# A change to a kernel

A Trainium2 kernel in raw Bass. Each change is traced through the code before it is run; then its result is given, and at the end why.

## The inputs

From the reference program:

~~~python
D_MODEL = 2048
BATCH = 1
SEQ = 256
DEPTH = 1
DEC_BATCH = 1
DEC_SEQ = 64
PAST_LEN = 512
CHUNK = 64
D_MIX = D_MODEL
GM_WIDTH = D_MIX // 2
GM_HEADS = 8
GM_HEAD_DIM = GM_WIDTH // GM_HEADS
GM_CHUNK = 128
M_WIDTH = D_MIX - GM_WIDTH
M_HEAD_DIM = 64
M_HEADS = M_WIDTH // M_HEAD_DIM
M_GROUPS = 4
M_STATE = 128
M_CONV = 4
CONV_DIM = M_WIDTH + 2 * M_GROUPS * M_STATE
SSD_CHUNK = CHUNK
IN_DIM = 2 * GM_WIDTH + M_WIDTH + CONV_DIM + M_HEADS
SPLITS = (GM_WIDTH, 2 * GM_WIDTH, 2 * GM_WIDTH + M_WIDTH, 2 * GM_WIDTH + M_WIDTH + CONV_DIM)
N_EGROUPS = 4
EXPERTS_PER_GROUP = 4
N_EXPERTS = N_EGROUPS * EXPERTS_PER_GROUP
TOP_K_INNER = 2
D_EXPERT = 512
N_MOD = 6
EPS = 1e-6
kernel_name = "hymba_gmlp_ssd_hmoe_stream_step"
~~~

The reference program's inputs, by name, type and shape:

~~~text
x_prompt: float32 [1, 256, 2048]
x_sample: float32 [1, 64, 2048]
state_ssm: float32 [1, 1, 16, 64, 128]
state_conv: float32 [1, 1, 3, 2048]
c_prompt: float32 [1, 2048]
c_sample: float32 [1, 2048]
norm1_g: float32 [1, 2048]
norm2_g: float32 [1, 2048]
w_ada: float32 [1, 2048, 12288]
b_ada: float32 [1, 12288]
w_in: float32 [1, 2048, 5136]
gm_ln_g: float32 [1, 1024]
gm_ln_b: float32 [1, 1024]
gm_w_s: float32 [1, 8, 128, 128]
gm_b_s: float32 [1, 8, 128]
conv_w: float32 [1, 4, 2048]
conv_b: float32 [1, 2048]
dt_bias: float32 [1, 16]
a_log: float32 [1, 16]
d_skip: float32 [1, 16]
mnorm_g: float32 [1, 1024]
w_out: float32 [1, 2048, 2048]
w_router_group: float32 [1, 2048, 4]
b_router_group: float32 [1, 4]
w_router_expert: float32 [1, 2048, 16]
b_router_expert: float32 [1, 16]
w_gate: float32 [1, 16, 2048, 512]
w_up: float32 [1, 16, 2048, 512]
w_down: float32 [1, 16, 512, 2048]
final_norm_g: float32 [2048]
~~~

## The kernel

This version passes the check below. Parts that the changes do not touch are left out, as marked.

~~~python
from contextlib import ExitStack
import concourse.bass as bass
from concourse import mybir
from concourse.alu_op_type import AluOpType as ALU
F32 = mybir.dt.float32
I32 = mybir.dt.int32
U32 = mybir.dt.uint32
ACT = mybir.ActivationFunctionType
AX = mybir.AxisListType
P = 128
D = 2048
KT = D // P
SEQ, DEC = 256, 64
TOK = SEQ + DEC
NT = [128, 128, 64]
OFF = [0, 128, 256]
STREAM = [0, 0, 1]
# ... lines 18 to 25 left out
N = 512
HALF = N // 2
FE = 512
NE = 16
# ... lines 30 to 36 stand in the diff
        self.i = self.per = self.base = None
    def loop(self, i, per):
        self.i, self.per, self.base = i, per, self.n
    def end(self, rounds):
        assert self.n == self.base + self.per, (self.n - self.base)
        self.n = self.base + self.per * rounds
        self.i = None
# ... lines 44 to 47 left out
def trunk(nc, x_prompt, x_sample, state_ssm, state_conv, c_prompt, c_sample, norm1_g, norm2_g, w_ada, b_ada,
# ... lines 49 to 52 left out
    with ctx:
        def sem(name):
            return ctx.enter_context(nc.semaphore(name))
        TOTAL = 53200
        arena = ctx.enter_context(nc.sbuf_tensor("arena", [P, TOTAL], F32))
        ptr = [0]
        def at(off, *dims):
            size = 1
            for d in dims:
                size *= d
            assert off + size <= TOTAL
            v = arena[:, off:off + size]
            if len(dims) == 2:
                v = v.rearrange("p (a b) -> p a b", a=dims[0])
            if len(dims) == 3:
                v = v.rearrange("p (a b c) -> p a b c", a=dims[0], b=dims[1])
            return v
        def take(*dims):
            size = 1
            for d in dims:
                size *= d
            off = ptr[0]
            ptr[0] += size
            return at(off, *dims)
        SLOT = 4096
        W0, W1, A0, A1, E0, E1 = range(6)
        ptr[0] = 4 * SLOT
        ident, upper, after, before, ones, iota = (take(P) for _ in range(6))
        cT = take(KT, 32)
        craw = take(2, KT)
        modrow = take(2, N)
        wdt = take(KT, HEADS)
        wr = take(KT, 20)
# ... lines 86 to 90 left out
        bada = take(6, KT)
        gn = take(2, KT)
        modp = take(2, 2, KT)
        modq = take(4, 2, KT)
# ... lines 95 to 98 left out
        st = take(96)
# ... lines 100 to 105 left out
        SA = R1 + 6144
# ... lines 107 to 111 left out
        MX = SA + 4608
        mixT = at(MX, 16, TOK)
        csto = at(MX, D)
        HT = MX + 5120
        hT = at(HT, KT, TOK)
# ... lines 117 to 127 left out
        WT = at(TE + 4096, 8, P)
        END = TE + 5120
# ... lines 130 to 138 stand in the diff
        slot_off = [0, SLOT, 2 * SLOT, 3 * SLOT, EB, EB + SLOT]
        slots_ada = [at(o, 2, D) for o in slot_off]
        slots_w = [at(o, 8, N) for o in slot_off]
        yrow = at(0, 6, D)
        Xe, XeT, Ye = at(HT, D), at(HT + 2048, KT, P), at(HT + 4096, D)
# ... lines 144 to 147 left out
        top1, top2, mask, gsel, prod = (take(3, NE) for _ in range(5))
        pay = take(3, COLS, 4)
        lg = take(3, 20)
# ... lines 151 to 163 stand in the diff
        slot_in = [sem(f"slot{k}_in") for k in range(6)]
        slot_used = [sem(f"slot{k}_used") for k in range(6)]
        x_in = [sem(f"x{j}_in") for j in range(3)]
        cond_in, rows_in, gmraw_in, straw_in, small_in = map(sem, ("cond_in", "rows_in", "gmraw_in", "straw_in", "small_in"))
        consts, pe_consts, cT_clear, cT_ready = map(sem, ("consts", "pe_consts", "cT_clear", "cT_ready"))
# ... lines 169 to 175 stand in the diff
        sa_x, sa_s, xs_out, scm_out, xdt_ready = map(sem, ("sa_x", "sa_s", "xs_out", "scm_out", "xdt_ready"))
        ta_ready, seg, e_out, m_ready, ydiag, yoff, y_read = map(
            sem, ("ta_ready", "seg", "e_out", "m_ready", "ydiag", "yoff", "y_read"))
# ... lines 179 to 181 left out
        lng_in, v_out, v_cen, v_sq, v_var, v_std, vn_ready, gmv_stored = map(
            sem, ("lng_in", "v_out", "v_cen", "v_sq", "v_var", "v_std", "vn_ready", "gmv_stored"))
# ... lines 184 to 192 stand in the diff
            sem, ("Pm_ready", "info", "idx_ready", "Xe_in", "XTp", "XeT_v", "XeT_s"))
        sil_out, hid_ready, HTp, hidT_ready, Ye_v, Ye_s, iout_ready, scattered, routed = map(
# ... lines 195 to 203 stand in the diff
                 2: ["sa0"], 3: ["sb0"], 4: ["sc0"], 5: ["sd0"], 7: ["se0"], 8: ["sf0", "sa1"],
                 9: ["sb1"], 10: ["sc1"], 11: ["sd1"], 12: ["se1"], 13: ["sf1", "sa2"],
                 14: ["sb2"], 15: ["sc2"], 16: ["sd2"], 17: ["se2"], 18: ["sf2", "mf", "ln"], 19: ["so"],
# ... lines 207 to 212 stand in the diff
        def _(sp):
# ... lines 214 to 216 left out
            def ada(slot, m, k):
                sp.dma_start(slots_ada[slot], w_ada_v[:, 2 * k:2 * k + 2, bass.ds(m * D, D)]).then_inc(slot_in[slot], 16)
# ... lines 219 to 270 left out
            sp.wait_ge(gmv_stored, 16)
            def expert(e, i):
# ... lines 273 to 278 stand in the diff
                    else:
                        w = w_gate if kind == "g" else w_up
                        src = w[0, bass.ds(e, 1)].rearrange("e (p t) n -> p (e t) n", t=KT)[:, 8 * half:8 * half + 8, :]
                        dst = slots_w[s]
# ... lines 283 to 287 left out
            passes = sp.value_load(nit[0:1, 0:1].bitcast(I32), min_val=1, max_val=PASSES)
# ... lines 289 to 293 left out
            ye_rows = ye_d.rearrange("(r h) (k n) -> r h k n", h=2, k=2)
            for j in range(3):
                for c in range(2):
# ... lines 297 to 303 stand in the diff
                sp.wait_ge(out_ready, j + 1)
                sp.dma_start(dst, x1[0:n, j, :]).then_inc(stored, 16)
            sp.wait_ge(stored, 48)
        @block.gpsimd
        def _(pool):
# ... lines 309 to 332 left out
            pool.dma_start(wdt, w_in[0].rearrange("(p t) n -> p t n", t=KT)[:, :, DT0:DT0 + HEADS]).then_inc(small_in, 16)
            pool.dma_start(wrg, w_router_group[0].rearrange("(p t) n -> p t n", t=KT)).then_inc(small_in, 16)
# ... lines 335 to 342 stand in the diff
                    pool.wait_ge(xin_out, 8 * i + (k + 2))
                    pool.tensor_copy(cst[:, bass.ds(c, 1), 0:3], xin[:, bass.ds(c, 1), SEQ:SEQ + 3])
                    pool.tensor_copy(cst[:, bass.ds(c, 1), 3:6], xin[:, bass.ds(c, 1), CW - 3:CW]).then_inc(raw_saved, 1)
# ... lines 346 to 353 stand in the diff
            pool.dma_start(lng[:, 0, :], gm_ln_g[0].partition_broadcast(P)).then_inc(lng_in, 16)
# ... lines 355 to 368 left out
            pool.wait_ge(slot_used[W1], 14)
            pool.wait_ge(gm_ready, 6)
# ... lines 371 to 419 stand in the diff
                act.activation(cT[:, :, b], craw[:, b, :], ACT.Silu).then_inc(cT_ready, 1)
            for j in range(3):
# ... lines 422 to 426 left out
                    act.wait_ge(ssq, j)
# ... lines 428 to 451 stand in the diff
                    if c == 0:
# ... lines 453 to 541 left out
            for n in range(4, 10):
                for quarter in range(4):
                    if quarter == 3:
# ... lines 545 to 565 stand in the diff
                    act.activation(h2T[:, 4 * q:4 * q + 4, OFF[j]:OFF[j] + NT[j]],
                                   PB[k % 4][:, :].rearrange("p (c l) -> p c l", c=4)[:, :, 0:NT[j]], ACT.Copy).then_inc(h2T_s, 1)
            act.wait_ge(gexp_in, 1)
            act.activation(gw, gw, ACT.Exp).then_inc(gexp, 1)
# ... lines 570 to 586 stand in the diff
                    i = NE * p + e
                    act.wait_ge(slot_used[E1], i + 1)
# ... lines 589 to 601 left out
        def _(pe):
            mm, tr = nc.tensor.matmul, nc.tensor.transpose
            def arrived(slot, uses):
                pe.wait_ge(slot_in[slot], 16 * uses)
            def ada(slot, t0):
                for t in (t0, t0 + 1):
                    for j in range(4):
                        last = mm(PB[7][32 * j:32 * j + 32, :], lhsT=cT[:, t, :], rhs=slots_ada[slot][:, t - t0, j * N:j * N + N],
                                  start=(t == 0), stop=(t == KT - 1))
                last.then_inc(slot_used[slot], 1)
            def tiles(banks, xT_, t, w, start, stop):
                for j in range(2):
                    mm(banks[j][:, :], lhsT=xT_[:, t, OFF[j]:OFF[j] + P], rhs=w, start=start, stop=stop)
                for k in range(2):
                    last = mm(banks[2][DEC * k:DEC * k + DEC, 0:HALF], lhsT=xT_[:, t, SEQ:TOK], rhs=w[:, HALF * k:HALF * k + HALF],
# ... lines 617 to 627 stand in the diff
                    if t == 0:
                        pe.wait_ge(xn, j + 1)
                    if t >= 4 and j == 0:
                        pe.wait_ge((hT_v, hT_s)[t % 2], (t - 4) // 2 + 1)
# ... lines 632 to 637 stand in the diff
            tr(PB[0][:, P:P + 16], rows16[0:16, :], ident[0:16, 0:16]).then_inc(rowsT, 1)
# ... lines 639 to 645 left out
            pe.wait_ge(hT_s, 7)
            for c in range(8):
# ... lines 648 to 654 stand in the diff
                for c in range(2):
                    pe.wait_ge(xin_out, 8 * i + (4 * c + 1))
                    if c == 0:
# ... lines 658 to 663 stand in the diff
                                          start=(half == 0 and t == 0), stop=(half == 1 and t == 7))
                        last.then_inc(slot_used[slot], 1)
# ... lines 666 to 817 left out
            with pe.Fori(0, 2) as i:
                for c, (sa, sb, na, nb) in enumerate(((A0, A1, 21, 21), (W0, W1, 15, 15))):
                    pe.wait_ge(outp_read, 6 * i + (3 * c + 1))
                    for half, slot, uses in ((0, sa, na), (1, sb, nb)):
                        arrived(slot, i + uses)
                        if half == 1 or c == 1:
                            pe.wait_ge(gT_out, 6)
# ... lines 825 to 850 stand in the diff
                    mm(PB[6][:, 16 * j:16 * j + 16], lhsT=before if k == j else ones, rhs=mask[:, k, :], start=(k == 0), stop=(k == j))
# ... lines 852 to 859 stand in the diff
                    last = mm(PB[7][:, 0:4], lhsT=Pm[:, j, :], rhs=pay[:, j, bass.ds(e, 1), :] if not isinstance(e, int) else pay[:, j, e, :],
                              start=(j == 0), stop=(j == 2))
                last.then_inc(info, 1)
# ... lines 863 to 869 left out
            def expert(i, few):
# ... lines 871 to 886 left out
# ... lines 887 to 892 stand in the diff
                for slot, t0 in ((W0, 0), (W1, 2)):
                    arrived(slot, i + 17)
                    for t in range(t0, t0 + 2):
                        for c in range(4):
# ... lines 897 to 901 left out
                            else:
                                last = mm(PB[2 + c // 2 + 2 * (c % 2)][:, :], lhsT=hidT[:, P * t:P * t + P], rhs=w,
                                          start=(t == 0), stop=(t == 3))
# ... lines 905 to 914 stand in the diff
# ... lines 915 to 920 left out
        def _(dve):
            V = nc.vector
            step = Steps(dve, dve_step)
            def col(k, n=1, r=P):
                return st[0:r, k:k + n]
# ... lines 926 to 945 left out
            for k in range(2):
                dve.wait_ge(gmT, k + 1)
                V.tensor_tensor(WT[:, 4 * k:4 * k + 4, :], PB[1 + k][:, :].rearrange("p (h t) -> p h t", h=4),
                                upper.unsqueeze(1).to_broadcast([P, 4, P]), ALU.mult).then_inc(gm_out_v, 1)
# ... lines 950 to 967 stand in the diff
                    t = bass.ds(8 * i + k, 1)
# ... lines 969 to 1116 left out
            for n in range(4, 10):
                for quarter in range(4):
# ... lines 1119 to 1131 stand in the diff
                        n = NT[j]
                        cols = bass.ds(1024 * i + N * c, N)
# ... lines 1134 to 1136 left out
                        else:
                            for h in range(2):
                                q = slice(DEC * h, DEC * h + DEC)
                                last = V.tensor_tensor(tmp[0:n, HALF * h:HALF * h + HALF], PB[4 * c + j][q, 0:HALF],
# ... lines 1141 to 1186 stand in the diff
# ... lines 1187 to 1220 left out
            def c16(a):
                return a.to_broadcast([P, 3, NE])
# ... lines 1223 to 1252 stand in the diff
                V.scalar_tensor_tensor(slotno, fold, small[:, one(i)], iota, ALU.mult, ALU.add).then_inc(slotno_ready, 1)
                dve.wait_ge(slotno_ready, i + 1)
                for j in range(3):
                    last = V.tensor_scalar(Pm[:, j, :], slotno, rk[:, j, one(i)], None, ALU.is_equal)
# ... lines 1257 to 1298 stand in the diff
                V.tensor_tensor(x1[0:n, j, :], x1[0:n, j, :], r0, ALU.add).then_inc(xf_ready, 1)
# ... lines 1300 to 1328 left out
~~~

## The check

Each version is built for the chip and then run in the instruction-level simulator with its race detector on. The run must end, and the outputs must be finite and agree with the reference within bounds. A version can fail by a data race, a semaphore race, a deadlock, NaN or inf, wrong values, a read of memory that it has not written, or a refusal by the build. The simulator fills memory that was never written with NaN and refuses most reads of bytes that still belong to an earlier tile.

## Change 1, to the kernel above

~~~diff
--- before.py
+++ after.py
@@ -30,7 +30,7 @@
 EPS = 1e-6
 OOB = 4096
 PASSES = 3
-COLS = PASSES * NE + 2
+COLS = PASSES * NE + 3
 class Steps:
     def __init__(self, eng, sem):
         self.eng, self.sem, self.n = eng, sem, 0
@@ -130,9 +130,10 @@
         stout = at(SA, 16, P)
         x1 = at(R1, 3, D)
         g1b = at(SA, 2, D)
-        h2p = at(SA, 2, D)
+        sq4 = at(SA + 4096, N)
         h2T = mixT
         s2b, a2b = at(HT, 2, D), at(HT + 4096, 2, D)
+        h2p = [at(SA, D), at(SA + 2048, D), at(SLOT, D)]
         tmp = modrow[:, 0, :]
         EB = VB
         assert EB + 2 * SLOT == END
@@ -151,13 +152,13 @@
         gw, goh, eoh1, eoh2, ein, eq, w4 = (take(3, 4) for _ in range(7))
         rt = take(3, 8)
         rk = take(3, COLS)
-        gtab, itab, iin, iout, nit, tokm = take(COLS), take(COLS), take(1), take(2), take(2), take(3)
+        gtab, itab, iin, iout, nit, tokm = take(COLS), take(COLS), take(1), take(1), take(2), take(3)
         small, small_pe = take(COLS), take(COLS)
-        in_add, out_add, half_add = take(COLS), take(COLS), take(COLS)
+        out_mul, out_add = take(COLS), take(COLS)
         hi, fold = take(1), take(P)
         assert ptr[0] <= MX, ptr[0]
         PB = [ctx.enter_context(nc.psum_tensor(f"bank{i}", [P, N], F32)) for i in range(8)]
-        mod_d = nc.dram_tensor("mod_rows", (6, 2, D), F32).ap()
+        mod_d = nc.dram_tensor("mod_rows", (4, 2, D), F32).ap()
         modf_d = nc.dram_tensor("mod_final", (4, 2, D), F32).ap()
         h2_d = nc.dram_tensor("h2_rows", (TOK, D), F32).ap()
         ye_d = nc.dram_tensor("expert_rows", (4 * TOK, D // 2), F32).ap()
@@ -169,7 +170,8 @@
         ssq, var, std, xn = map(sem, ("ssq", "var", "std", "xn"))
         xT, hT_v, hT_s = map(sem, ("xT", "hT_v", "hT_s"))
         rowsT, rows_out, gmT, gm_out_v, stTp, st_out = map(sem, ("rowsT", "rows_out", "gmT", "gm_out_v", "stTp", "st_out"))
-        modrow_out, mod_stored, modp_in, h1_ready = map(sem, ("modrow_out", "mod_stored", "modp_in", "h1_ready"))
+        modrow_out, mod_stored, modT, mod_ready, h1_v, h1_s = map(
+            sem, ("modrow_out", "mod_stored", "modT", "mod_ready", "h1_v", "h1_s"))
         xin_out, raw_saved, conv_acc, conv_silu, pads = map(sem, ("xin_out", "raw_saved", "conv_acc", "conv_silu", "pads"))
         dtp, dt_read, adt_ready, cum, cum_out, spe = map(sem, ("dtp", "dt_read", "adt_ready", "cum", "cum_out", "spe"))
         cs_t, cs_out, cs_stored = map(sem, ("cs_t", "cs_out", "cs_stored"))
@@ -184,9 +186,10 @@
         mixp, mix_read, u_out, gm_ready, gT, gT_out = map(sem, ("mixp", "mix_read", "u_out", "gm_ready", "gT", "gT_out"))
         modq_in, modf_ready, modf_stored, g1_in, s2_in, xr_in = map(
             sem, ("modq_in", "modf_ready", "modf_stored", "g1_in", "s2_in", "xr_in"))
-        outp_read, x1_ready, ssq2, var2, std2, h2_ready, h2_stored = map(
-            sem, ("outp_read", "x1_ready", "ssq2", "var2", "std2", "h2_ready", "h2_stored"))
-        h2Tp, h2T_v, h2T_s, lgp, lg_read = map(sem, ("h2Tp", "h2T_v", "h2T_s", "lgp", "lg_read"))
+        outp_read, x1_ready, ssq2, var2, std2, rstd2, h2_ready, h2_sample, tab_clear = map(
+            sem, ("outp_read", "x1_ready", "ssq2", "var2", "std2", "rstd2", "h2_ready", "h2_sample", "tab_clear"))
+        h2_stored = [sem(f"h2_stored{j}") for j in range(3)]
+        h2Tp, h2T_v, h2T_s, lgp = map(sem, ("h2Tp", "h2T_v", "h2T_s", "lgp"))
         gexp, gexp_in, mask_ready, rankp, tables, xf_ready = map(
             sem, ("gexp", "gexp_in", "mask_ready", "rankp", "tables", "xf_ready"))
         Pm_ready, info, idx_ready, Xe_in, XTp, XeT_v, XeT_s = map(
@@ -195,9 +198,8 @@
             sem, ("sil_out", "hid_ready", "HTp", "hidT_ready", "Ye_v", "Ye_s", "iout_ready", "scattered", "routed"))
         tail_in, fsq, fvar, fstd, out_ready, stored = map(
             sem, ("tail_in", "fsq", "fvar", "fstd", "out_ready", "stored"))
-        yrow_in = [sem(f"yrow{j}_in") for j in range(3)]
-        a_ready, dt_abs, Xe_clear, gather_due, scatter_due, Ye_free = map(
-            sem, ("a_ready", "dt_abs", "Xe_clear", "gather_due", "scatter_due", "Ye_free"))
+        a_ready, dt_abs, Xe_clear, indirect_due, Ye_free = map(
+            sem, ("a_ready", "dt_abs", "Xe_clear", "indirect_due", "Ye_free"))
         dve_step, pool_step, iota_int, slotno_ready = map(sem, ("dve_step", "pool_step", "iota_int", "slotno_ready"))
         block = ctx.enter_context(nc.Block())
         HOOKS = {0: ["cs"], 1: ["cum"],
@@ -207,6 +209,8 @@
                  20: ["gm0"], 21: ["gm1"], 22: ["gm2"], 23: ["gu0"]}
         def pos(c):
             return 4 * (3 - c // 4) + c % 4
+        def by_t(a, out=False):
+            return a.rearrange("q (t p) -> q p t" if out else "q (p t) -> q p t", t=KT)
         def col_of(n):
             return XBC0 + 3 * N - N * n
         @block.sync
@@ -273,6 +277,9 @@
                 for s, kind, half in order:
                     if not isinstance(i, int) or before_moe[s]:
                         sp.wait_ge(slot_used[s], i + before_moe[s])
+                    if isinstance(i, int) and s == W1:
+                        sp.wait_ge(h2_stored[2], 16)
+                        sp.wait_ge(h2Tp, 12)
                     if kind == "d":
                         src = w_down[0, bass.ds(e, 1)].rearrange("e (t p) n -> p (e t) n", p=P)[:, 2 * half:2 * half + 2, :]
                         dst = slots_ada[s]
@@ -297,7 +304,7 @@
                     r = c * TOK + OFF[j]
                     for h in range(2):
                         sp.dma_start(yrow[0:NT[j], 2 * j + c, :].rearrange("q (k h n) -> q h k n", k=2, h=2)[:, h],
-                                     ye_rows[r:r + NT[j], h]).then_inc(yrow_in[j], 16)
+                                     ye_rows[r:r + NT[j], h]).then_inc(x_in[j], 16)
             for j in range(3):
                 n = NT[j]
                 dst = y_prompt[0, OFF[j]:OFF[j] + n, :] if j < 2 else y_sample[0]
@@ -335,8 +342,6 @@
             pool.dma_start(wre, w_router_expert[0].rearrange("(p t) n -> p t n", t=KT)).then_inc(small_in, 16)
             pool.dma_start(br[:, 0:4], b_router_group[0].partition_broadcast(P)).then_inc(small_in, 16)
             pool.dma_start(br[:, 4:20], b_router_expert[0].partition_broadcast(P)).then_inc(small_in, 16)
-            pool.wait_ge(mod_stored, 64)
-            pool.dma_start(modp, mod_d[0:2].rearrange("m b (p t) -> p m b t", t=KT)).then_inc(modp_in, 16)
             with pool.Fori(0, 2) as i:
                 for k in range(8):
                     c = 8 * i + k
@@ -346,8 +351,8 @@
             pool.wait_ge(cs_out, 4)
             pool.dma_start(conv_prompt[0, 0], csto[0:3, :]).then_inc(cs_stored, 16)
             pool.dma_start(conv_sample[0, 0], csto[3:6, :]).then_inc(cs_stored, 16)
-            pool.wait_ge(mod_stored, 192)
-            pool.dma_start(modq, mod_d[2:6].rearrange("m b (p t) -> p m b t", t=KT)).then_inc(modq_in, 16)
+            pool.wait_ge(mod_stored, 128)
+            pool.dma_start(modq, mod_d.rearrange("m b (p t) -> p m b t", t=KT)).then_inc(modq_in, 16)
             pool.wait_ge(modf_ready, 1)
             pool.dma_start(modf_d.rearrange("m b (p t) -> p m b t", t=KT), modq).then_inc(modf_stored, 16)
             pool.wait_ge(ydiag, 12)
@@ -371,49 +376,77 @@
             for b in range(2):
                 pool.dma_start(s2b[:, b, :], modf_d[1, b].partition_broadcast(P)).then_inc(s2_in, 16)
                 pool.dma_start(a2b[:, b, :], modf_d[2, b].partition_broadcast(P)).then_inc(s2_in, 16)
-            for j in range(3):
-                pool.wait_ge(h2_ready, j + 1)
-                pool.dma_start(h2_d[OFF[j]:OFF[j] + NT[j], :], h2p[0:NT[j], j % 2, :]).then_inc(h2_stored, 16)
-            pool.wait_ge(h2_stored, 48)
+            pool.wait_ge(s2_in, 64)
+            pool.wait_ge(slot_used[W1], 16)
+            pool.wait_ge(rstd2, 1)
+            o = by_t(h2p[2][0:DEC], out=True)
+            step(pool.scalar_tensor_tensor(o, by_t(x1[0:DEC, 2, :]), st[0:DEC, 11:12], by_t(a2b[0:DEC, 1, :]), ALU.mult, ALU.mult))
+            pool.tensor_tensor(o, o, by_t(s2b[0:DEC, 1, :]), ALU.add).then_inc(h2_sample, 1)
+            pool.wait_ge(h2_sample, 1)
+            pool.dma_start(h2_d[SEQ:TOK, :], h2p[2][0:DEC]).then_inc(h2_stored[2], 16)
+            pool.wait_ge(h2_stored[1], 16)
+            pool.wait_ge(h2Tp, 8)
+            pool.memset(arena[:, SA + 2048:MX], 0.0).then_inc(tab_clear, 1)
+            pool.wait_ge(h2_ready, 2)
+            pool.memset(Xe, 0.0).then_inc(Xe_clear, 1)
+            last_row, last_result, last_half = pool.to_reg(TOK - 1), pool.to_reg(2 * TOK - 1), pool.to_reg(4 * TOK - 1)
+            def few_of(i):
+                return pool.value_load(small_pe[0:1, slice(i, i + 1) if isinstance(i, int) else bass.ds(i, 1)].bitcast(I32), min_val=0, max_val=1)
+            def gather(i):
+                few = few_of(i)
+                def rows(n):
+                    pool.sem_inc(indirect_due, 1)
+                    pool.indirect_dma_start(out=Xe[0:n], out_offset=None, in_=h2_d,
+                                            in_offset=bass.IndirectOffsetOnAxis(ap=iin[0:n].bitcast(U32), axis=0),
+                                            bounds_check=last_row, oob_is_err=False).then_inc(Xe_in, 16)
+                with pool.If(few > 0):
+                    rows(64)
+                with pool.Else():
+                    rows(P)
+            def scatter(i):
+                few = few_of(i)
+                def rows(dst, src, last):
+                    pool.sem_inc(indirect_due, 1)
+                    pool.indirect_dma_start(out=dst, out_offset=bass.IndirectOffsetOnAxis(ap=iout.bitcast(U32), axis=0),
+                                            in_=src, in_offset=None, bounds_check=last, oob_is_err=False).then_inc(scattered, 16)
+                with pool.If(few > 0):
+                    rows(ye_d, Ye[:, 0:1024], last_half)
+                with pool.Else():
+                    rows(ye_d.rearrange("(r h) n -> r (h n)", h=2), Ye, last_result)
+            pool.wait_ge(Xe_clear, 1)
+            for k in range(3):
+                pool.wait_ge(h2_stored[k], 16)
+            pool.wait_ge(idx_ready, 1)
+            gather(0)
+            pool.sem_inc(Ye_free, 1)
             pool.wait_ge(tables, 1)
             passes = pool.value_load(nit[0:1, 0:1].bitcast(I32), min_val=1, max_val=PASSES)
-            last_row, last_half = pool.to_reg(TOK - 1), pool.to_reg(4 * TOK - 1)
-            def gather():
-                pool.sem_inc(gather_due, 1)
-                pool.indirect_dma_start(out=Xe, out_offset=None, in_=h2_d,
-                                        in_offset=bass.IndirectOffsetOnAxis(ap=iin.bitcast(U32), axis=0),
-                                        bounds_check=last_row, oob_is_err=False).then_inc(Xe_in, 16)
-            pool.wait_ge(Xe_clear, 1)
-            pool.wait_ge(idx_ready, 1)
-            gather()
-            pool.sem_inc(Ye_free, 1)
+            pool.wait_ge(idx_ready, 2)
+            pool.wait_ge(XTp, 4)
+            gather(1)
             with pool.Fori(0, passes) as p:
                 with pool.Fori(0, NE) as e:
                     i = NE * p + e
-                    pool.wait_ge(idx_ready, i + 2)
-                    pool.wait_ge(XTp, 4 * i + 4)
-                    gather()
+                    pool.wait_ge(idx_ready, i + 3)
+                    pool.wait_ge(XTp, 4 * i + 8)
+                    gather(i + 2)
                     pool.wait_ge(iout_ready, i + 1)
                     pool.wait_ge(Ye_v, 2 * i + 3)
                     pool.wait_ge(Ye_s, 2 * i + 3)
-                    pool.sem_inc(scatter_due, 1)
-                    for h in range(2):
-                        pool.indirect_dma_start(out=ye_d, out_offset=bass.IndirectOffsetOnAxis(ap=iout[:, h:h + 1].bitcast(U32), axis=0),
-                                                in_=Ye[:, 1024 * h:1024 * h + 1024], in_offset=None, bounds_check=last_half,
-                                                oob_is_err=False).then_inc(scattered, 16)
-                    pool.wait_ge(scattered, 32 * i + 32)
+                    scatter(i)
+                    pool.wait_ge(scattered, 16 * i + 16)
                     pool.sem_inc(Ye_free, 1)
-            pool.wait_ge(Xe_in, 16 * NE * passes + 16)
+            pool.wait_ge(Xe_in, 16 * NE * passes + 32)
             pool.sem_inc(routed, 1)
             pool.wait_ge(cs_stored, 32)
         @block.scalar
         def _(act):
             act.sem_inc(modrow_out, 1)
             act.sem_inc(xin_out, 1)
+            for b, src in enumerate((c_prompt, c_sample)):
+                act.dma_start(craw[:, b, :], src[0].rearrange("(p t) -> p t", t=KT)).then_inc(cond_in, 16)
             for j, (src, n) in enumerate(((x_prompt[0, 0:P, :], P), (x_prompt[0, P:SEQ, :], P), (x_sample[0], DEC))):
                 act.dma_start(x[0:n, j, :], src).then_inc(x_in[j], 16)
-            for b, src in enumerate((c_prompt, c_sample)):
-                act.dma_start(craw[:, b, :], src[0].rearrange("(p t) -> p t", t=KT)).then_inc(cond_in, 16)
             act.wait_ge(cond_in, 32)
             act.wait_ge(cT_clear, 1)
             for b in range(2):
@@ -428,24 +461,33 @@
                 act.activation(sq[0:n, :], x[0:n, j, :], ACT.Square, accum_out=st[0:n, j:j + 1]).then_inc(ssq, 1)
             act.wait_ge(var, 1)
             act.activation(st[:, 6:9], st[:, 3:6], ACT.Sqrt).then_inc(std, 1)
-            def modrow_move(m, buf, used):
+            def modrow_out_of_bank(buf, used):
                 act.wait_ge(slot_used[A1], used)
                 act.activation(modrow[:, buf, :], PB[7][:, :], ACT.Copy).then_inc(modrow_out, 1)
+            def modrow_move(m, buf, used):
+                modrow_out_of_bank(buf, used)
                 act.wait_ge(modrow_out, m + 2)
                 for b in range(2):
-                    act.dma_start(mod_d[bass.ds(m, 1), b].rearrange("m (j n) -> (m j) n", j=4),
+                    act.dma_start(mod_d[bass.ds(m - 2, 1), b].rearrange("m (j n) -> (m j) n", j=4),
                                   modrow[b:b + 97:32, buf, :]).then_inc(mod_stored, 16)
-            modrow_move(0, 0, 2)
-            modrow_move(1, 1, 4)
+            modrow_out_of_bank(0, 2)
             for t in range(1, KT, 2):
                 act.wait_ge(xT, t + 1)
                 act.activation(hT[:, t, :], PB[3 + t % 4][:, 0:TOK], ACT.Copy).then_inc(hT_s, 1)
             act.wait_ge(stTp, 2)
             for k in range(2):
                 act.activation(stT[:, 1, k * N:k * N + N], PB[3 + k][:, :], ACT.Copy).then_inc(st_out, 1)
+            modrow_out_of_bank(1, 4)
+            act.wait_ge(mod_ready, 2)
+            act.wait_ge(hT_v, 8)
+            for t in range(2, KT, 3):
+                for b, (o, n) in enumerate(((0, SEQ), (SEQ, DEC))):
+                    last = act.activation(hT[:, t, o:o + n], hT[:, t, o:o + n], ACT.Identity,
+                                          scale=modp[:, 1, b, t:t + 1], bias=modp[:, 0, b, t:t + 1])
+                last.then_inc(h1_s, 1)
             act.wait_ge(small_in, 176)
             act.activation(hb[:, 1, :], hb[:, 1, :], ACT.Exp).then_inc(a_ready, 1)
-            act.wait_ge(mod_stored, 64)
+            act.wait_ge(mod_ready, 1)
             with act.Fori(0, 2) as i:
                 for c in range(2):
                     act.wait_ge(slot_used[W1], 2 * i + (5 + c))
@@ -545,21 +587,26 @@
                         evac(n)
                         if n in (5, 7):
                             if n == 5:
-                                act.wait_ge(mod_stored, 128)
+                                act.wait_ge(mod_stored, 64)
                             modrow_move((n + 3) // 2, (n - 5) // 2, 4 + 2 * (n + 1))
                     for name in HOOKS.get(4 * (n - 4) + quarter, []):
                         hook(name)
             hook("gu1")
-            for j in range(3):
-                n = NT[j]
-                act.wait_ge(x1_ready, 1)
-                if j:
-                    act.wait_ge(ssq2, j)
-                act.activation(h2p[0:n, 1, :], x1[0:n, j, :], ACT.Square,
-                               accum_out=st[0:n, j:j + 1]).then_inc(ssq2, 1)
+            act.sem_inc(ssq2, 1)
+            with act.Fori(0, 2) as i:
+                for c in range(2):
+                    for j in range(3):
+                        n = NT[j]
+                        act.wait_ge(x1_ready, 6 * i + (3 * c + j + 1))
+                        act.wait_ge(ssq2, 6 * i + (3 * c + j + 1))
+                        act.activation(sq4[0:n], x1[0:n, j, bass.ds(1024 * i + N * c, N)], ACT.Square,
+                                       accum_out=st[0:n, bass.ds(6 * i + (3 * c + j), 1)]).then_inc(ssq2, 1)
             act.wait_ge(var2, 1)
             act.activation(st[:, 6:9], st[:, 3:6], ACT.Sqrt).then_inc(std2, 1)
             for k in range(3 * 4):
+                if k in (0, 4):
+                    act.wait_ge(h2_ready, k // 4 + 1)
+                    act.dma_start(h2_d[OFF[k // 4]:OFF[k // 4] + P, :], h2p[k // 4]).then_inc(h2_stored[k // 4], 16)
                 if k % 2:
                     j, q = k // 4, k % 4
                     act.wait_ge(h2Tp, k + 1)
@@ -570,17 +617,17 @@
             act.wait_ge(gexp_in, 2)
             act.activation(rt[:, :, 2:3], rt[:, :, 1:2], ACT.Exp).then_inc(gexp, 1)
             act.wait_ge(gexp_in, 2)
-            act.wait_ge(h2_stored, 48)
+            act.wait_ge(h2_stored[0], 16)
             for b in range(2):
                 act.dma_start(g2b[:, b, :], modf_d[3, b].partition_broadcast(P)).then_inc(tail_in, 16)
             act.dma_start(gfin, final_norm_g.partition_broadcast(P)).then_inc(tail_in, 16)
-            act.wait_ge(tables, 1)
-            passes = act.value_load(nit[0:1, 0:1].bitcast(I32), min_val=1, max_val=PASSES)
             def xt_out(i):
                 for k in (1, 3):
                     act.wait_ge(XTp, 4 * i + (k + 1))
                     act.activation(XeT[:, 4 * k:4 * k + 4, :], PB[2 + k][:, :].rearrange("p (c l) -> p c l", c=4), ACT.Copy).then_inc(XeT_s, 1)
             xt_out(0)
+            act.wait_ge(tables, 1)
+            passes = act.value_load(nit[0:1, 0:1].bitcast(I32), min_val=1, max_val=PASSES)
             act.sem_inc(Ye_s, 1)
             with act.Fori(0, passes) as p:
                 with act.Fori(0, NE) as e:
@@ -617,11 +664,9 @@
                               start=start, stop=stop)
                 return last
             pe.wait_ge(cT_ready, 2)
-            with pe.Fori(0, 2) as m:
-                pe.wait_ge(modrow_out, m + 1)
-                for k in range(8):
-                    arrived(k % 4, 2 * m + (k // 4 + 1))
-                    ada(k % 4, 2 * k)
+            for k in range(8):
+                arrived(k % 4, k // 4 + 1)
+                ada(k % 4, 2 * k)
             pe.wait_ge(pe_consts, 1)
             for t in range(KT):
                 for j in range(3):
@@ -632,6 +677,10 @@
                     n = NT[j]
                     last = tr(PB[3 + t % 4][:, OFF[j]:OFF[j] + n], x[0:n, j, :].rearrange("q (p t) -> q t p", t=KT)[:, t, :], ident[0:n, 0:n])
                 last.then_inc(xT, 1)
+            pe.wait_ge(modrow_out, 2)
+            for k in range(4):
+                arrived(k, 3)
+                ada(k, 2 * k)
             pe.wait_ge(rows_in, 80)
             for c in range(16):
                 tr(PB[0][:, 8 * pos(c):8 * pos(c) + 8], rows8[0:8, c * P:c * P + P], ident[0:8, 0:8])
@@ -648,7 +697,19 @@
                 last = tr(PB[3 + c // 4][:, P * (c % 4):P * (c % 4) + P], straw[:, c, :], ident)
                 if c % 4 == 3:
                     last.then_inc(stTp, 1)
-            pe.wait_ge(h1_ready, 1)
+            for k in range(4, 8):
+                arrived(k % 4, 4)
+                ada(k % 4, 2 * k)
+            pe.wait_ge(modrow_out, 3)
+            pe.wait_ge(hT_v, 8)
+            pe.wait_ge(hT_s, 8)
+            for m in range(2):
+                for t in range(KT):
+                    for j in range(4):
+                        q = slice(32 * j, 32 * j + 32)
+                        last = mm(PB[6][q, 384 + 32 * m + 2 * t:386 + 32 * m + 2 * t], lhsT=modrow[q, m, t::KT], rhs=ident[q, 32 * j:32 * j + 2],
+                                  start=True, stop=True)
+            last.then_inc(modT, 1)
             pe.wait_ge(rows_out, 1)
             pe.wait_ge(gm_out_v, 2)
             with pe.Fori(0, 2) as i:
@@ -658,6 +719,9 @@
                         pe.wait_ge(st_out, 2)
                     for half, slot in ((0, W0), (1, W1)):
                         arrived(slot, 2 * i + (5 + c))
+                        if c == 0:
+                            pe.wait_ge(h1_v, (6, 11)[half])
+                            pe.wait_ge(h1_s, (2, 5)[half])
                         for ch in range(4):
                             for t in range(8):
                                 last = mm(PB[ch][:, 0:TOK], lhsT=slots_w[slot][:, t, ch * P:ch * P + P], rhs=hT[:, 8 * half + t, :],
@@ -825,26 +889,33 @@
                         for k, t in enumerate(range(8, 16) if half == 0 else (4, 5, 6, 7, 0, 1, 2, 3)):
                             last = tiles(PB[4 * c:4 * c + 3], mixT, t, slots_w[slot][:, t % 8, :], half == 0 and k == 0, half == 1 and k == 7)
                         last.then_inc(slot_used[slot], 1)
+            def logits(j):
+                pe.wait_ge(h2T_v, 2 * j + 2)
+                pe.wait_ge(h2T_s, 2 * j + 2)
+                for t in range(KT):
+                    last = mm(PB[7][0:NT[j], 32 * j:32 * j + 20], lhsT=h2T[:, t, OFF[j]:OFF[j] + NT[j]], rhs=wr[:, t, :],
+                              start=(t == 0), stop=(t == KT - 1))
+                last.then_inc(lgp, 1)
             for k in range(12):
                 j, q = k // 4, k % 4
                 n = NT[j]
                 if q == 0:
-                    pe.wait_ge(h2_ready, j + 1)
+                    if j < 2:
+                        pe.wait_ge(h2_ready, j + 1)
+                    else:
+                        pe.wait_ge(h2_sample, 1)
                 if k == 0:
                     pe.wait_ge(outp_read, 16)
                 if k >= 4:
                     pe.wait_ge((h2T_v, h2T_s)[k % 2], (k - 4) // 2 + 1)
                 for c in range(4):
                     t = 4 * q + c
-                    last = tr(PB[k % 4][:, P * c:P * c + n], h2p[0:n, j % 2, P * t:P * t + P], ident[0:n, 0:n])
+                    last = tr(PB[k % 4][:, P * c:P * c + n], h2p[j][0:n, P * t:P * t + P], ident[0:n, 0:n])
                 last.then_inc(h2Tp, 1)
-            for j in range(3):
-                pe.wait_ge(h2T_v, 2 * j + 2)
-                pe.wait_ge(h2T_s, 2 * j + 2)
-                for t in range(KT):
-                    last = mm(PB[7][0:NT[j], 32 * j:32 * j + 20], lhsT=h2T[:, t, OFF[j]:OFF[j] + NT[j]], rhs=wr[:, t, :],
-                              start=(t == 0), stop=(t == KT - 1))
-            last.then_inc(lgp, 1)
+                if k == 7:
+                    logits(0)
+            logits(1)
+            logits(2)
             pe.wait_ge(mask_ready, 1)
             for j in range(3):
                 for k in range(j + 1):
@@ -852,8 +923,6 @@
             for k in range(3):
                 last = mm(PB[6][:, 48:64], lhsT=ones, rhs=mask[:, k, :], start=(k == 0), stop=(k == 2))
             last.then_inc(rankp, 1)
-            pe.wait_ge(tables, 1)
-            passes = pe.value_load(nit[0:1, 0:1].bitcast(I32), min_val=1, max_val=PASSES)
             def slot_info(i, e):
                 pe.wait_ge(Pm_ready, i + 1)
                 for j in range(3):
@@ -887,6 +956,7 @@
                 for t in range(2 if few else 4):
                     last = tr(PB[6][:, P * t:P * t + P], hid[:, P * t:P * t + P], ident)
                 last.then_inc(HTp, 1)
+                slot_info(i + 2, i + 2)
                 pe.wait_ge(hidT_ready, i + 1)
                 pe.wait_ge(XeT_v, 2 * i + 4)
                 pe.wait_ge(XeT_s, 2 * i + 4)
@@ -905,10 +975,12 @@
                     last.then_inc(slot_used[slot], 1)
             slot_info(0, 0)
             transpose_rows(0)
+            slot_info(1, 1)
+            pe.wait_ge(tables, 1)
+            passes = pe.value_load(nit[0:1, 0:1].bitcast(I32), min_val=1, max_val=PASSES)
             with pe.Fori(0, passes) as p:
                 with pe.Fori(0, NE) as e:
                     i = NE * p + e
-                    slot_info(i + 1, i + 1)
                     few = pe.value_load(small_pe[0:1, bass.ds(i, 1)].bitcast(I32), min_val=0, max_val=1)
                     pe.wait_ge(XeT_v, 2 * i + 2)
                     pe.wait_ge(XeT_s, 2 * i + 2)
@@ -950,18 +1022,21 @@
             dve.wait_ge(xT, 16)
             step(V.memset(xin[:, :, 0:3], 0.0))
             V.tensor_copy(xin[:, :, 3 + SEQ:6 + SEQ], cwT[:, :, 5:8]).then_inc(pads, 1)
-            dve.wait_ge(small_in, 176)
-            dve.wait_ge(modp_in, 16)
-            for k in range(2):
-                step(V.tensor_tensor(modp[:, k], modp[:, k], bada[:, k:k + 1, :].to_broadcast([P, 2, KT]), ALU.add))
-            step(V.scalar_tensor_tensor(modp[:, 1], modp[:, 1], 1.0, gn[:, 0:1, :].to_broadcast([P, 2, KT]), ALU.add, ALU.mult))
             V.tensor_copy(wr[:, :, 0:4], wrg)
             V.tensor_copy(wr[:, :, 4:20], wre)
+            dve.wait_ge(modT, 1)
+            for k in range(2):
+                step(V.tensor_tensor(modp[:, k], PB[6][:, 384 + 32 * k:416 + 32 * k].rearrange("p (t b) -> p b t", b=2),
+                                     bada[:, k:k + 1, :].to_broadcast([P, 2, KT]), ALU.add))
+            V.scalar_tensor_tensor(modp[:, 1], modp[:, 1], 1.0, gn[:, 0:1, :].to_broadcast([P, 2, KT]), ALU.add, ALU.mult).then_inc(mod_ready, 2)
+            dve.wait_ge(mod_ready, 2)
             dve.wait_ge(hT_s, 8)
             for t in range(KT):
+                if t % 3 == 2:
+                    continue
                 for b, (o, n) in enumerate(((0, SEQ), (SEQ, DEC))):
                     last = V.tensor_scalar(hT[:, t, o:o + n], hT[:, t, o:o + n], modp[:, 1, b, t:t + 1], modp[:, 0, b, t:t + 1], ALU.mult, ALU.add)
-            last.then_inc(h1_ready, 1)
+                last.then_inc(h1_v, 1)
             with dve.Fori(0, 2) as i:
                 step.loop(i, 8 * 3)
                 for k in range(8):
@@ -1119,13 +1194,12 @@
                     for name in HOOKS.get(4 * (n - 4) + quarter, []):
                         hook(name)
             hook("gu1")
-            dve.wait_ge(mod_stored, 192)
+            dve.wait_ge(mod_stored, 128)
             V.memset(tmp, 0.0).then_inc(outp_read, 4)
             dve.wait_ge(outp_read, 4)
             dve.wait_ge(g1_in, 32)
             dve.wait_ge(xr_in, 48)
             with dve.Fori(0, 2) as i:
-                step.loop(i, 6)
                 for c, slot in enumerate((A1, W1)):
                     dve.wait_ge(slot_used[slot], i + (21, 15)[c])
                     for j in range(3):
@@ -1141,46 +1215,39 @@
                                                        g1b[q, 1, bass.ds(1024 * i + (N * c + HALF * h), HALF)], ALU.mult)
                         last.then_inc(outp_read, 1)
                         dve.wait_ge(outp_read, k)
-                        step(V.tensor_tensor(x1[0:n, j, cols], x1[0:n, j, cols], tmp[0:n], ALU.add))
-                step.end(2)
-            V.memset(col(0, 3), 1.0).then_inc(x1_ready, 1)
-            dve.wait_ge(ssq2, 3)
+                        V.tensor_tensor(x1[0:n, j, cols], x1[0:n, j, cols], tmp[0:n], ALU.add).then_inc(x1_ready, 1)
+                        dve.wait_ge(x1_ready, 6 * i + (3 * c + j + 1))
+            dve.wait_ge(ssq2, 13)
+            V.tensor_tensor(col(0, 3), col(0, 3), col(3, 3), ALU.add)
+            step(V.tensor_tensor(col(6, 3), col(6, 3), col(9, 3), ALU.add))
+            step(V.tensor_tensor(col(0, 3), col(0, 3), col(6, 3), ALU.add))
             V.tensor_scalar(col(3, 3), col(0, 3), 1.0 / D, EPS, ALU.mult, ALU.add).then_inc(var2, 1)
             dve.wait_ge(std2, 1)
-            step(V.reciprocal(col(9, 3), col(6, 3)))
+            V.reciprocal(col(9, 3), col(6, 3)).then_inc(rstd2, 1)
+            dve.wait_ge(rstd2, 1)
             dve.wait_ge(s2_in, 64)
-            def by_t(a):
-                return a.rearrange("q (p t) -> q p t", t=KT)
             def h2_out(k):
                 j, q = k // 4, k % 4
                 dve.wait_ge(h2Tp, k + 1)
                 V.tensor_copy(h2T[:, 4 * q:4 * q + 4, OFF[j]:OFF[j] + NT[j]],
                               PB[k % 4][:, :].rearrange("p (c l) -> p c l", c=4)[:, :, 0:NT[j]]).then_inc(h2T_v, 1)
-            for j in range(3):
-                n = NT[j]
-                if j == 2:
-                    dve.wait_ge(h2_stored, 32)
-                    dve.wait_ge(h2Tp, 4)
-                o = h2p[0:n, j % 2, :].rearrange("q (t p) -> q p t", t=KT)
-                b = STREAM[j]
-                step(V.scalar_tensor_tensor(o, by_t(x1[0:n, j, :]), col(9 + j, 1, n), by_t(a2b[0:n, b, :]), ALU.mult, ALU.mult))
-                V.tensor_tensor(o, o, by_t(s2b[0:n, b, :]), ALU.add).then_inc(h2_ready, 1)
+            for j in range(2):
+                o = by_t(h2p[j], out=True)
+                step(V.scalar_tensor_tensor(o, by_t(x1[:, j, :]), col(9 + j), by_t(a2b[:, 0, :]), ALU.mult, ALU.mult))
+                V.tensor_tensor(o, o, by_t(s2b[:, 0, :]), ALU.add).then_inc(h2_ready, 1)
                 if j:
-                    h2_out(4 * j - 4)
-                    h2_out(4 * j - 2)
-            h2_out(8)
-            h2_out(10)
-            dve.wait_ge(h2_ready, 3)
-            dve.wait_ge(h2_stored, 48)
-            step(V.memset(arena[:, SA + 2048:MX], 0.0))
-            V.memset(Xe, 0.0).then_inc(Xe_clear, 1)
+                    h2_out(0)
+                    h2_out(2)
+            for k in (4, 6, 8, 10):
+                h2_out(k)
+            dve.wait_ge(tab_clear, 1)
             V.tensor_scalar(tokm, tok, 1.0, -float(OOB), ALU.mult, ALU.add)
             V.tensor_scalar(hi, tok[:, 0:1], 63.5, None, ALU.is_gt)
             V.tensor_scalar(fold, iota, 63.5, -64.0, ALU.is_gt, ALU.mult)
             step(V.memset(rk, -1.0))
             for k in range(3):
                 V.tensor_scalar(w4[:, k, :], iota[:, 0:4], -1.0, 4.0, ALU.mult, ALU.add)
-            dve.wait_ge(lgp, 1)
+            dve.wait_ge(lgp, 3)
             for j in range(3):
                 last = V.tensor_tensor(lg[0:NT[j], j, :], PB[7][0:NT[j], 32 * j:32 * j + 20], br[0:NT[j], :], ALU.add)
             step(last)
@@ -1223,30 +1290,22 @@
             step(V.tensor_tensor(gsel, top1, c16(rt[:, :, 6:7]), ALU.mult))
             step(V.tensor_tensor(prod, top2, c16(rt[:, :, 7:8]), ALU.mult))
             step(V.tensor_tensor(gsel, gsel, prod, ALU.add))
-            for p in range(PASSES):
+            def payload(p):
                 c = slice(NE * p, NE * p + NE)
                 step(V.tensor_copy(pay[:, :, c, 0], c16(tokm.unsqueeze(2))))
                 step(V.scalar_tensor_tensor(pay[:, :, c, 1], top2, float(TOK), c16(tokm.unsqueeze(2)), ALU.mult, ALU.add))
-                step(V.tensor_scalar(pay[:, :, c, 1], pay[:, :, c, 1], 2.0, None, ALU.mult))
                 step(V.tensor_copy(pay[:, :, c, 2], gsel))
-            dve.wait_ge(rankp, 1)
             ranks = PB[6][:, 0:48].rearrange("p (j e) -> p j e", j=3)
-            for p in range(PASSES):
+            def rank(p):
+                c = slice(NE * p, NE * p + NE)
                 step(V.scalar_tensor_tensor(prod, ranks, 1.0 - P * p, mask, ALU.add, ALU.mult))
-                step(V.tensor_scalar(rk[:, :, NE * p:NE * p + NE], prod, -1.0, None, ALU.add))
-            for p in range(PASSES):
-                step(V.tensor_scalar(small[:, NE * p:NE * p + NE], PB[6][:, 48:64], P * p + 64.5, None, ALU.is_lt))
-            V.tensor_copy(small_pe.bitcast(I32), small)
-            V.tensor_scalar(half_add, small, float(OOB), 1.0, ALU.mult, ALU.add)
-            step(V.tensor_scalar(out_add, small, hi, None, ALU.mult))
-            V.tensor_scalar(in_add, out_add, float(OOB), float(OOB), ALU.mult, ALU.add)
-            step(V.tensor_scalar(out_add, out_add, float(2 * OOB), None, ALU.add))
-            step(V.tensor_reduce(rt[:, 0, 0:1], PB[6][:, 48:64], AX.X, ALU.max))
-            step(V.tensor_scalar(rt[:, 0, 1:2], rt[:, 0, 0:1], float(2 * P), 1.0, ALU.is_gt, ALU.add))
-            step(V.tensor_scalar(rt[:, 0, 0:1], rt[:, 0, 0:1], float(P), None, ALU.is_gt))
-            V.tensor_tensor(nit[:, 0:1].bitcast(I32), rt[:, 0, 0:1], rt[:, 0, 1:2], ALU.add).then_inc(tables, 1)
-            dve.wait_ge(tables, 1)
-            passes = dve.value_load(nit[0:1, 0:1].bitcast(I32), min_val=1, max_val=PASSES)
+                step(V.tensor_scalar(rk[:, :, c], prod, -1.0, None, ALU.add))
+                step(V.tensor_scalar(small[:, c], PB[6][:, 48:64], P * p + 64.5, None, ALU.is_lt))
+            def slot_tables(c):
+                V.tensor_copy(small_pe[:, c].bitcast(I32), small[:, c])
+                step(V.tensor_scalar(out_mul[:, c], small[:, c], 1.0, None, ALU.add))
+                step(V.tensor_scalar(out_add[:, c], small[:, c], hi, None, ALU.mult))
+                step(V.scalar_tensor_tensor(out_add[:, c], out_mul[:, c], float(OOB), out_add[:, c], ALU.mult, ALU.add))
             def one(i):
                 return slice(i, i + 1) if isinstance(i, int) else bass.ds(i, 1)
             def pick(i):
@@ -1257,42 +1316,55 @@
                 last.then_inc(Pm_ready, 1)
             def indices(i):
                 dve.wait_ge(info, i + 1)
-                V.tensor_tensor(itab[:, one(i)], PB[7][:, 1:2], out_add[:, one(i)], ALU.add)
+                V.scalar_tensor_tensor(itab[:, one(i)], PB[7][:, 1:2], out_mul[:, one(i)], out_add[:, one(i)], ALU.mult, ALU.add)
                 V.tensor_copy(gtab[:, one(i)], PB[7][:, 2:3])
-                V.tensor_tensor(iin.bitcast(U32), PB[7][:, 0:1], in_add[:, one(i)], ALU.add).then_inc(idx_ready, 1)
+                V.tensor_scalar(iin.bitcast(U32), PB[7][:, 0:1], float(OOB), None, ALU.add).then_inc(idx_ready, 1)
+            payload(0)
+            dve.wait_ge(rankp, 1)
+            rank(0)
+            slot_tables(slice(0, NE))
+            pick(0)
+            indices(0)
+            for p in range(1, PASSES):
+                payload(p)
+                rank(p)
+            slot_tables(slice(NE, COLS))
+            step(V.tensor_reduce(rt[:, 0, 0:1], PB[6][:, 48:64], AX.X, ALU.max))
+            step(V.tensor_scalar(rt[:, 0, 1:2], rt[:, 0, 0:1], float(2 * P), 1.0, ALU.is_gt, ALU.add))
+            step(V.tensor_scalar(rt[:, 0, 0:1], rt[:, 0, 0:1], float(P), None, ALU.is_gt))
+            V.tensor_tensor(nit[:, 0:1].bitcast(I32), rt[:, 0, 0:1], rt[:, 0, 1:2], ALU.add).then_inc(tables, 1)
+            dve.wait_ge(tables, 1)
+            passes = dve.value_load(nit[0:1, 0:1].bitcast(I32), min_val=1, max_val=PASSES)
             def xt_out(i):
                 for k in (0, 2):
                     dve.wait_ge(XTp, 4 * i + (k + 1))
                     V.tensor_copy(XeT[:, 4 * k:4 * k + 4, :], PB[2 + k][:, :].rearrange("p (c l) -> p c l", c=4)).then_inc(XeT_v, 1)
-            pick(0)
-            indices(0)
             pick(1)
             xt_out(0)
+            indices(1)
+            pick(2)
             dve.sem_inc(Ye_v, 1)
             dve.sem_inc(hid_ready, 1)
             with dve.Fori(0, passes) as p:
                 with dve.Fori(0, NE) as e:
                     i = NE * p + e
-                    dve.wait_ge(Xe_in, 16 * i + 16)
-                    indices(i + 1)
-                    pick(i + 2)
-                    dve.wait_ge(idx_ready, i + 1)
-                    dve.wait_ge(Ye_free, i + 1)
-                    V.tensor_copy(iout[:, 0:1].bitcast(U32), itab[:, one(i)])
-                    V.tensor_tensor(iout[:, 1:2].bitcast(U32), itab[:, one(i)], half_add[:, one(i)], ALU.add).then_inc(iout_ready, 1)
                     dve.wait_ge(slot_used[A1], i + 23)
                     dve.wait_ge(sil_out, i + 1)
                     V.scalar_tensor_tensor(hid, PB[1][:, :], gtab[:, one(i)], sil, ALU.mult, ALU.mult).then_inc(hid_ready, 1)
                     xt_out(i + 1)
                     dve.wait_ge(HTp, i + 1)
                     V.tensor_copy(hidT, PB[6][:, :]).then_inc(hidT_ready, 1)
+                    indices(i + 2)
+                    pick(i + 3)
+                    dve.wait_ge(Ye_free, i + 1)
+                    V.tensor_copy(iout.bitcast(U32), itab[:, one(i)]).then_inc(iout_ready, 1)
                     dve.wait_ge(slot_used[W1], i + 17)
                     for k in (0, 2):
                         V.tensor_copy(Ye[:, k * N:k * N + N], PB[2 + k][:, :]).then_inc(Ye_v, 1)
             dve.wait_ge(tail_in, 48)
             for j in range(3):
                 n, b = NT[j], STREAM[j]
-                dve.wait_ge(yrow_in[j], 64)
+                dve.wait_ge(x_in[j], 80)
                 r0, r1 = yrow[0:n, 2 * j, :], yrow[0:n, 2 * j + 1, :]
                 step(V.tensor_tensor(r0, r0, r1, ALU.add))
                 step(V.tensor_tensor(r0, r0, g2b[0:n, b, :], ALU.mult))
~~~

### Trace

**Step 1. Hunks in order.**
- `COLS` goes from 50 to 51.
- `sq4` is at SA+4096, and `h2p` becomes three buffers: SA, SA+2048 and SLOT. `iout` is one wide, `out_mul` replaces `in_add`/`half_add`, and `mod_d` has 4 rows.
- New semaphores are `modT`, `mod_ready`, `h1_v`, `h1_s`, `rstd2`, `h2_sample`, `tab_clear`, `h2_stored[3]` and `indirect_due`. `modp_in`, `h1_ready` and `yrow_in` go.
- SP: extra waits before the first W1 expert load; the tail uses `x_in[j]`.
- Pool: the modp DMA goes. It now computes the sample h2, clears the tables, and gathers and scatters under `few`.
- PE: ada m=1 is split, modT matmuls go into PB[6] 384:448, logits are per j, and `slot_info` runs two ahead.
- DVE: modp comes from PB[6], `small_in` and `modp_in` waits are removed, and tables and index pipeline are reordered.

**Step 2. ada split and banks.** For m=0, slot k%4 needs uses 1 and 2; for m=1, uses 3 and 4. ACT's `modrow_out_of_bank(0, 2)` and `(1, 4)` match A1 counts of 2 and 4. PE writes PB[7] for m=1 only after `modrow_out` reaches 2 (initial 1 plus the first copy). The SP load order is in lines left out.

**Step 3. modT.** Row 32j+b of modrow holds d = 512j+c. `modrow[q, m, t::KT]` gives 32 columns, so the output partition is 32j+c//16, which is d//16, and the column is 2t+b. That is the `(p t)` layout. Could the four row tiles collide in PB[6]? Tile j always writes quadrant j, so the quadrants differ; the Trainium skill's PSUM page measured collisions for different row tiles in one bank × quadrant, though it also quotes a stricter vendor sentence about the bank. The bank was last read at t=15, which is covered by `pe.wait_ge(hT_s, 8)`. Each matmul is its own `start=True` group, and clearing bits leaves data.

**Step 4. h1 affine.** DVE takes 0,1,3,4,6,7 (6 below t=8) and 11 in all; ACT takes 2,5 (2) and 5 in all. PE waits `(6, 11)` and `(2, 5)`. ACT rereads its own hT[5]: `mod_ready` follows modT, which follows PE's `hT_s` 8 and `hT_v` 8, so completion is ordered.

**Step 5. Waits removed on DVE.** The old sequence was `dve.wait_ge(small_in, 176)`, `dve.wait_ge(modp_in, 16)`, modp, then the wr copies. The new sequence after `dve.wait_ge(xT, 16)` is the pads, `V.tensor_copy(wr[:, :, 0:4], wrg)`, `V.tensor_copy(wr[:, :, 4:20], wre)`, `dve.wait_ge(modT, 1)`, then the read of `bada` and `gn`. Who writes `wrg`? `pool.dma_start(wrg, ...).then_inc(small_in, 16)`, and `wre` likewise. Is there another path from that completion to DVE?
- xT comes from PE transposes of x, behind `xn`, `hT_v` and `hT_s`. None of the printed waits counts small_in.
- modT comes from `modrow_out`, `hT_v` and `hT_s`, and it is waited after the copies anyway.
- ACT waits `small_in` 176 only after its h1 share, later than both, and DVE does not follow it here.

The diff adds no other DVE wait on `small_in`. Lines 926 to 945 are left out and unchanged; a second wait there would have made the removed one redundant. On the printed lines the DMA write of `wrg` and `wre` and the DVE read are unordered. Early issue is not completion: the Trainium skill's DMA page says that only the full semaphore count shows the data has landed.

**Step 6. mod_d and modrow.** m=2..5 store to rows 0..3, 32 increments each, total 128. The waits of 64 and 128 fit. Buffer 0 is rewritten for m=2 after `mod_ready`, hence after PE's read.

**Step 7. ssq2.** Initial 1 plus 12 gives 13, and DVE waits 13. Columns 0..11 are summed in four groups of three. The old memset of col(0,3) is gone; rows 64.. of sample columns keep first-norm statistics, whose preparation is partly left out. They feed no live row.

**Step 8. h2.** h2p[2] occupies 4096..6144, inside W1. Pool waits `slot_used[W1]` 16, the last out-projection use (15 at i=0, 16 at i=1). SP's next W1 load waits `h2_stored[2]` and `h2Tp` 12. The table memset over SA+2048..MX waits `h2_stored[1]` and `h2Tp` 8. The Xe memset overlaps s2b row 0, last read before `h2_ready` 2. Pool's operands are all SBUF.

**Step 9. Index arithmetic.** With few: 2(row−4096)+8192+hi = 2·row+hi. Without: row. Unmatched slots give at least 4096, above 1279 and 639. The 640×2048 view of `ye_d` holds the same bytes. Scatter counts 16 per trip, matching `16 * i + 16`.

**Step 10. Two-ahead pipeline.** `iin` is rewritten by `indices(i+2)`; the old Xe_in wait is gone. DVE's `xt_out(i+1)` waits XTp 4(i+1)+3, and those transposes consume gather i+1. PE's wait on Xe_in is in left-out lines. In the last trip i=47, `gather` and `indices` use 49 and `pick` uses 50, the last column of 51. Columns 48..50 of `small` and `pay` are zero from the memset. Gathers total 16·passes+2, matching `+ 32`. Trip 0: `gather(2)` needs idx_ready 3 and XTp 8, both produced without it, so no cycle appears.

**Step 11. Tail.** `x_in[j]` holds 16 and gains four DMAs, giving 80. `g2b`/`gfin` now wait on `h2_stored[0]` plus `gexp_in` 2, which follows all the logits. Their addresses are left out.

**Step 12. Weighing.** The only printed fault is the lost `small_in` wait: DVE reads `wrg` and `wre`, then `bada` and `gn`, with no order to the Pool DMA for at least the first two. It is independent of schedule for a race detector; if the data happened to be late, unwritten values would be read instead. The forecast is a data race, with the hidden DVE lines as the main doubt.

Verdict before the run: it fails with a data race (chance of passing: 34 in 100).

### Result

The version was refused by the build.

~~~text
ValueError: I-710: Engine Pool is invalid for TensorScalarPtr instruction. Must be DVE. A scalar_tensor_tensor runs only on the Vector engine (DVE), and the compiler refuses the program. Use nc.vector.scalar_tensor_tensor
  line 1398, in kernel: trunk(nc, *args)
  line 314, in trunk: @block.gpsimd
  line 383, in _: step(pool.scalar_tensor_tensor(o, by_t(x1[0:DEC, 2, :]), st[0:DEC, 11:12], by_t(a2b[0:DEC, 1, :]), ALU.mult, ALU.mult))
~~~

## Trying a fix

The message names line 383, inside the Pool block: `pool.scalar_tensor_tensor(...)` becomes a `TensorScalarPtr` instruction, and the build accepts that form only on DVE. Change 1 set this off by moving the sample rows' h2 from DVE to Pool and keeping the fused call. Step 8 of the trace checked that Pool's operands are in SBUF, but not the instruction. The fused call computes x1 * rstd * a2b. A repair that keeps this work on Pool has to supply both products there in an accepted form, before the `s2b` add. Plain `tensor_tensor` does so, with `st[0:DEC, 11:12]` broadcast along the row. A Pool `tensor_scalar` with that column as its scalar might meet the same refusal. Moving the work back to DVE would undo the split. No other printed Pool line makes this call.

~~~diff
--- before.py
+++ after.py
@@ -381,5 +381,6 @@
             pool.wait_ge(rstd2, 1)
             o = by_t(h2p[2][0:DEC], out=True)
-            step(pool.scalar_tensor_tensor(o, by_t(x1[0:DEC, 2, :]), st[0:DEC, 11:12], by_t(a2b[0:DEC, 1, :]), ALU.mult, ALU.mult))
+            step(pool.tensor_tensor(o, by_t(x1[0:DEC, 2, :]), by_t(a2b[0:DEC, 1, :]), ALU.mult))
+            step(pool.tensor_tensor(h2p[2][0:DEC], h2p[2][0:DEC], st[0:DEC, 11:12].to_broadcast([DEC, D]), ALU.mult))
             pool.tensor_tensor(o, o, by_t(s2b[0:DEC, 1, :]), ALU.add).then_inc(h2_sample, 1)
             pool.wait_ge(h2_sample, 1)
~~~

Both products are now plain two-input Pool instructions over SBUF, each followed by `step`, so the in-place scaling and the add see finished data. The multiplication order changes only rounding. One more `step` adds a count outside any loop. The main risk is the fault of step 5, which the refusal hid: DVE reads `wrg` and `wre` without a printed wait on `small_in`. Unless a left-out line covers it, a race follows. Chance of passing: 42 in 100.

The patched version failed with a data race.

~~~text
RaceCondition: Single-core race (core 0)
READ(arena) without proper synchronization with prior op WRITE(arena) that updates small_in to 128, but this READ only waited on small_in >= 0. The prior op is SDMA packets on SWDGE queue 0 (qPoolDynamic) engines 0,1,2,3,4,5,6,7,8,9,10,11,12,13,14,15 (#14 on engine 0).
Prior Instruction I-400 :  PL DMACopy out=[dt.float32@arena_set+19299:[[53200, 128], [1, 64]]] in=[dt.float32@in_w_router_group_dram_set:[[64, 128], [1, 64]]] queue=qPoolDynamic mode=Copy oob_is_err=True cce_op=AluOpType.bypass single_packet=False ant_dge_precooked=False  update:S[small_in]+=16
Current Instruction I-3881 : DVE TensorCopy out=[dt.float32@arena_set+18976:[[53200, 128], [20, 16], [1, 4]]] in=[dt.float32@arena_set+19299:[[53200, 128], [1, 64]]] 
~~~

### A second try, on top of the first

The first cause was right: the refusal is gone, and the fault that it hid now shows, the one that step 5 of the trace found. The prior write, I-400, is Pool's DMA of `w_router_group` into `wrg` and brings `small_in` to 128. The reader, I-3881, is DVE's `V.tensor_copy(wr[:, :, 0:4], wrg)`, which has waited on `small_in` only for 0. Change 1 deleted `dve.wait_ge(small_in, 176)`; `modT` comes after both `wr` copies and counts none of these DMAs. The repair has to order DVE behind the landed data. A wait for 128 would not show that `wrg` or `wre` has landed, since the other DMAs on `small_in` can fill that count. The full 176, which ACT also awaits, placed before the copies, covers `wrg` and `wre`, and later reads of `br` too.

~~~diff
--- before.py
+++ after.py
@@ -1024,4 +1024,5 @@
             step(V.memset(xin[:, :, 0:3], 0.0))
             V.tensor_copy(xin[:, :, 3 + SEQ:6 + SEQ], cwT[:, :, 5:8]).then_inc(pads, 1)
+            dve.wait_ge(small_in, 176)
             V.tensor_copy(wr[:, :, 0:4], wrg)
             V.tensor_copy(wr[:, :, 4:20], wre)
~~~

DVE now reaches both copies only after all eleven increments of 16. Pool issues the printed loads before its first printed wait, and the earlier kernel held DVE on the same count before h1, so a deadlock is unlikely. `modp_in` stays removed, because modp comes from PB[6]. The remaining risk is another race later on, in the reordered index pipeline, the moved memsets or the tail, partly in left-out lines; the trace found no second one. Chance of passing: 77 in 100.

The patched version passed the check.

The run confirms both mends together: the build accepts the program and the race is gone, in the simulator only, since the patched version was not run on a chip. The patch cures both faults. Pool keeps the sample tile, at the price of a third Pool instruction; DVE keeps modp from PB[6], but now holds both `wr` copies for `small_in`. The first hunk was not run to the end without the second.

## Why change 1 failed

The rule that decides the refusal is one of engine and opcode, not of memory: `scalar_tensor_tensor` is not available on Pool. It comes from the build's message. Before the change the sample tile's product ran on DVE, in the loop `for j in range(3)`, and that protected it. The form that Pool accepts already stood in the next Pool line, a `tensor_tensor`.

The second fault has its own rule: a read of what a DMA wrote must be ordered after that DMA's completion, here by a wait of the reading engine or through another engine that has waited for it. The Trainium skill's DMA page says that only the full count shows that the data has landed. Before the change, the deleted wait stood in front of the `wr` copies.

On a chip. The build refuses this version, so no program exists and nothing reaches a chip.

The trace in hindsight. Step 8 missed the refusal. It closed the Pool block with "Pool's operands are all SBUF", which tests the memory rule and assumes that every builder on `pool` is legal there. The printed diff showed the move: `V.scalar_tensor_tensor` for j = 2 left the DVE loop and `pool.scalar_tensor_tensor` appeared. The other printed Pool compute calls are `tensor_copy`, `tensor_tensor` and `memset`; every other printed `scalar_tensor_tensor` is on DVE.

Step 5 was right, and the run after the first try showed its race on `wrg`. The patched version restores `dve.wait_ge(small_in, 176)` and passes. Step 12 called this the only printed fault, which is false: the refused Pool line is printed in the diff. The verdict was right that the version fails, but wrong about how, since a refusal by the build precedes any race.

Step 10 stated that columns 48 to 50 of `small` and `pay` are "zero from the memset" without placing either table inside `SA + 2048` to `MX`.

To carry over. When a change moves a compute instruction from DVE to Pool, check that Pool accepts that opcode and form, `scalar_tensor_tensor` above all, as well as where its operands lie. Do this before looking for races, since a refusal by the build comes first and can hide them.
